# A change to a kernel

A Trainium2 kernel in Tile. Each change is traced through the code before it is run; then its result is given, and at the end why.

## The inputs

From the reference program:

~~~python
D_MODEL = 1024
BATCH = 1
SEQ = 1024
DEPTH = 1
CTX_LEN = 256
GRID_W = 64
EPS = 1e-6
ATT_HEADS = 8
ATT_KV_HEADS = 2
ATT_GROUP = ATT_HEADS // ATT_KV_HEADS
ATT_HEAD_DIM = 64
WINDOW = 128
ATT_BLOCK = 128
ROPE_BASE = 10000.0
ROPE_AXIS_DIM = ATT_HEAD_DIM // 2
ML_HEADS = 4
ML_V_DIM = 128
ML_QK_DIM = 64
ML_CHUNK = 64
ML_CONV = 3
ATT_WIDTH = ATT_HEADS * ATT_HEAD_DIM
ATT_KV_WIDTH = ATT_KV_HEADS * ATT_HEAD_DIM
ML_WIDTH = ML_HEADS * ML_V_DIM
ML_QK_WIDTH = ML_HEADS * ML_QK_DIM
ML_GATES = 4 * ML_HEADS
MIX_WIDTH = ATT_WIDTH + ML_WIDTH
FFN_HIDDEN = -(-8 * D_MODEL // (3 * 256)) * 256
COLS = (ATT_WIDTH, ATT_KV_WIDTH, ATT_KV_WIDTH, ML_QK_WIDTH, ML_QK_WIDTH, ML_WIDTH, ML_WIDTH, ML_GATES)
IN_WIDTH = sum(COLS)
SPLIT_AT = tuple(sum(COLS[:i + 1]) for i in range(len(COLS) - 1))
kernel_name = 'hymba_style_mlstm_swa_sandwich_adaln_block'
_drawn_inputs = setup_inputs
def setup_inputs(seed: int = 0) -> dict:
    key = jax.random.key(seed)
    ks = jax.random.split(key, 20)
    nrm = lambda k, shape, s: jax.random.normal(k, shape, jnp.float32) * s
    fgt = jnp.linspace(3.0, 6.0, ML_HEADS, dtype=jnp.float32)
    zh = jnp.zeros((ML_HEADS,), jnp.float32)
    gate_base = jnp.concatenate([zh, fgt, zh, fgt])
    return {
        'x': nrm(ks[0], (BATCH, SEQ, D_MODEL), 1.0),
        'c': nrm(ks[1], (BATCH, D_MODEL), 1.0),
        'ctx': nrm(ks[2], (BATCH, CTX_LEN, D_MODEL), 1.0),
        'c_ctx': nrm(ks[3], (D_MODEL,), 1.0),
        'w_ada': nrm(ks[4], (DEPTH, D_MODEL, 6 * D_MODEL), 0.5 * D_MODEL ** -0.5),
        'b_ada': nrm(ks[5], (DEPTH, 6 * D_MODEL), 0.02),
        'g_pre_mix': 1.0 + nrm(ks[6], (DEPTH, D_MODEL), 0.05),
        'w_in': nrm(ks[7], (DEPTH, D_MODEL, IN_WIDTH), D_MODEL ** -0.5),
        'w_conv_qk': nrm(ks[8], (DEPTH, ML_CONV, 2 * ML_QK_WIDTH), ML_CONV ** -0.5),
        'b_gates': gate_base[None, :] + nrm(ks[9], (DEPTH, ML_GATES), 0.1),
        'attn_sink': nrm(ks[10], (DEPTH, ATT_HEADS), 0.5),
        'g_mlstm_out': 1.0 + nrm(ks[11], (DEPTH, ML_WIDTH), 0.05),
        'w_out': nrm(ks[12], (DEPTH, MIX_WIDTH, D_MODEL), MIX_WIDTH ** -0.5),
        'g_post_mix': 1.0 + nrm(ks[13], (DEPTH, D_MODEL), 0.05),
        'g_pre_ffn': 1.0 + nrm(ks[14], (DEPTH, D_MODEL), 0.05),
        'w_ffn_in': nrm(ks[15], (DEPTH, D_MODEL, 2 * FFN_HIDDEN), D_MODEL ** -0.5),
        'w_ffn_out': nrm(ks[16], (DEPTH, FFN_HIDDEN, D_MODEL), FFN_HIDDEN ** -0.5),
        'g_post_ffn': 1.0 + nrm(ks[17], (DEPTH, D_MODEL), 0.05),
    }
def setup_inputs(seed=0):
    import zlib
    import numpy as np
    out = dict(_drawn_inputs(seed))
    spreads = {}
    factors = {'g_pre_mix': 2.849,
     'attn_sink': 64.0,
     'g_mlstm_out': 4.108,
     'g_post_mix': 3.656,
     'g_pre_ffn': 2.853,
     'g_post_ffn': 3.802}
    for name, (base, spread) in spreads.items():
        noise = np.random.default_rng([zlib.crc32(name.encode()), seed]).standard_normal(out[name].shape)
        drawn = base * np.exp(spread * noise) if base else spread * noise
        out[name] = __import__('jax').numpy.asarray(drawn.astype(out[name].dtype))
    for name, factor in factors.items():
        out[name] = (out[name] * factor).astype(out[name].dtype)
    return out
~~~

## The kernel

This version passes the check below. Parts that the changes do not touch are left out, as marked.

~~~python
from contextlib import ExitStack
import numpy as np
import concourse.bacc as bacc
import concourse.bass as bass
import concourse.tile as tile
from concourse import mybir
from concourse.bass_utils import run_bass_kernel_spmd
F32 = mybir.dt.float32
F32R = mybir.dt.float32r
AF = mybir.ActivationFunctionType
ALU = mybir.AluOpType
PSUM = bass.MemoryType.PSUM
# ... lines 13 to 19 left out
NC_ = L // P
# ... lines 21 to 39 left out
def body(tc, x, ctx, xtr, vecs, bcv, bada, gqm, gqf, wada, wmod, wsq, wt, wout, wfi, wfo,
# ... lines 41 to 114 left out
    Vc = vp[1].tile([P, NC_, 4, 129], F32, name="Vc")
# ... lines 116 to 164 left out
    def prep_c(i, parts=(0, 1)):
        xt, r = xts[i], st[:, 10 + i:11 + i]
        if 1 not in parts:
            pin(act.activation(hraw[i].rearrange("p a b -> p (a b)"), xt, AF.Square, accum_out=st[:, i:i + 1]))
            pin(act.activation(r, st[:, i:i + 1], AF.Sqrt, bias=epst, scale=1.0 / D))
            return
        if 0 not in parts:
            pin(dve.reciprocal(r, r))
            pin(pool.tensor_scalar(xt, xt, r, 1.0, MUL, MUL))
            return
        q = act.activation(xt if i >= XT else hraw[i].rearrange("p a b -> p (a b)"), xt, AF.Square, accum_out=st[:, i:i + 1])
        if i:
            pin(q)
        pin(act.activation(r, st[:, i:i + 1], AF.Sqrt, bias=epst, scale=1.0 / D))
        q = dve.reciprocal(r, r)
        if i <= ET:
            pin(q)
        if i < XT:
            q = pool.tensor_scalar(xt, xt, r, 1.0, MUL, MUL)
            if i <= ET:
                pin(q)
    pts = {}
    def prep_t(i, keep=False, parts=(0, 1)):
        xt = xts[i]
        if i >= XT:
            pts[i] = pa.tile([P, 4, P], F32, name="pt", tag="tp", bufs=2)[:, 0]
            pe.matmul(pts[i], st[:, 10 + i:11 + i].broadcast_to([P, P]), ident, start=True, stop=True)
            return
        for b in parts:
            pt = pa.tile([P, 4, P], F32, name="pt", tag="tp", bufs=2)
            for k in range(4):
                kk = 4 * b + k
                t = pe.transpose(pt[:, k, :], xt[:, kk * P:(kk + 1) * P], ident)
                if keep:
                    pin(t)
            pts.setdefault(i, []).append(pt)
    raw2 = {}
    def prep_m(i):
        if i not in pts:
            prep_t(i)
# ... lines 205 to 235 left out
    def ld(t):
        for z in t.split():
            if z[0] == "x":
                chain(prep_l, int(z[1:]))
            elif z[0] == "m":
                chain(wm_load, int(z[1]), int(z[2]))
            else:
                chain(wq_load, int(z[1]))
# ... lines 244 to 253 left out
    def mod_t(q):
        pcl[q] = pa.tile([P, 4, P], F32, name=f"pcol{q}", tag="gx" if q < 2 else "tp", bufs=2)
        for k in range(4):
            pin(pe.transpose(pcl[q][:, k, :], rr[:, k * P:(k + 1) * P], ident))
# ... lines 258 to 260 left out
        o = hs_[:, :, :, f]
        t = bb[:, :, f].rearrange("p s (o k) -> p s o k", o=1).broadcast_to([P, 2, 2, 2])
        for g in range(4):
            pin(dve.tensor_tensor(o, pv_[:, g, :, 0:2], t, ADD))
            t = o
        pin(dve.tensor_tensor(scol[:, :, f], scol[:, :, f],
                              vec[:, VGPM + 2 * q:VGPM + 2 * q + 2].rearrange("p (o k) -> p o k", o=1).broadcast_to([P, 2, 2]), MUL))
    def w_(q):
        b, k = q // 2, 2 * (q % 2)
        w = wraw[q % 2]
        return ((w1h[b][:, k:k + 2], w1l[b][:, k:k + 2], w[:, 0:544].rearrange("p (k n) -> p k n", k=2)),
                (w2h[b][:, k:k + 2], w2l[b][:, k:k + 2], w[:, 544:1312].rearrange("p (k n) -> p k n", k=2)))
    def w_hi(q):
        for h_, l_, w in w_(q):
            pin(act.copy(h_, w))
    def w_lo(q, i):
        h_, l_, w = w_(q)[i]
        pin(dve.tensor_tensor(l_, w, h_.bitcast(F32), SUB))
    def t_cp(i, b, e):
        o = hraw[i][:, 4 * b:4 * b + 4]
        pin(act.copy(o, pts[i][b]) if e is act else dve.tensor_copy(o, pts[i][b]))
    def hpart(t, i, q):
        return t[q // 2][:, 2 * (q % 2):2 * (q % 2) + 2, i * P:(i + 1) * P]
    def h_ts(i, q):
        for k in (2 * q, 2 * q + 1):
            pin(dve.tensor_scalar(hraw[i][:, k], hraw[i][:, k], scol[:, 0, k:k + 1], hcol[:, 0, k:k + 1], MUL, ADD))
    def h_hi(i, q):
        pin(act.copy(hpart(hh, i, q), hraw[i][:, 2 * q:2 * q + 2]))
    def h_lo(i, q):
        pin(dve.tensor_tensor(hpart(hl, i, q), hraw[i][:, 2 * q:2 * q + 2], hpart(hh, i, q).bitcast(F32), SUB))
    sps = {}
    def sq(i, q, mid=None):
        if not q:
            sps[i] = [pa.tile([P, 512], F32, name=f"slab{i}{j}", tag="mm" if i < 2 else "gx", bufs=4 if i < 2 else 2)[:, :n]
                      for j, n in ((0, 272), (1, 384))]
        b, k0 = q // 2, 2 * (q % 2)
        (a1, l1), (a2, l2) = ((w1h[b], w1l[b]), (w2h[b], w2l[b]))
        A, B = sps[i]
        n = 0
        for w, o, lo_, f, e in ((a1, A, 0, 1, 0), (a2, B, 0, 1, 0), (l1, A, 0, 0, 0), (a1, A, 1, 0, 1), (a2, B, 1, 0, 0), (l2, B, 0, 0, 1)):
            for k in (k0, k0 + 1):
                h_ = (hl if lo_ else hh)[b][:, k, i * P:(i + 1) * P]
                r = pin(pe.matmul(o, h_, w[:, k], start=bool(f) and not q and k == k0, stop=bool(e) and q == 3 and k > k0))
                n += 1
                if mid and n == 6:
                    mid()
        return r.ins
    dve.tensor_copy(bb[:, 0], bcol(0))
    dve.tensor_scalar(bb[:, 1], bcol(1), 1.0, None, ADD)
    ld("x0 m00 m01 m02 m03 w0 x1 m10 m11 m12 m13 w1 x2")
    warm(20)
    prep_c(0)
    pr_mm(0, 0)
    prep_t(0, True)
    t_cp(0, 0, act)
    t_cp(0, 1, dve)
    warm(3)
    pr_mm(0, 1)
    ld("m20 m21 m22 m23")
    mod_row(0)
    warm(2)
    mod_t(0)
    w_hi(0)
    mod_col(0)
    warm(6)
    h_ts(0, 0)
    h_hi(0, 0)
    w_lo(0, 0)
    h_lo(0, 0)
    w_lo(0, 1)
    ld("w2")
    sq(0, 0)
    prep_c(1)
    pr_mm(1, 0)
    warm(1)
    prep_t(1, True)
    t_cp(1, 0, act)
    h_ts(1, 0)
    h_hi(1, 0)
    t_cp(1, 1, dve)
# ... lines 341 to 347 stand in the diff
    mod_col(1)
    h_ts(0, 1)
    h_hi(0, 1)
# ... lines 351 to 357 stand in the diff
    h_hi(1, 1)
    h_lo(1, 1)
    pr_mm(2, 0)
    sq(1, 1)
    prep_t(2, True)
    t_cp(2, 0, act)
    h_ts(2, 0)
    h_hi(2, 0)
    pr_mm(2, 1)
    mod_row(2)
    h_ts(2, 1)
    h_hi(2, 1)
    t_cp(2, 1, act)
    h_lo(2, 0)
    h_lo(2, 1)
    sq(2, 0, lambda: mod_t(2))
    w_hi(2)
    mod_col(2)
    h_ts(0, 2)
    h_hi(0, 2)
    w_lo(2, 0)
    h_lo(0, 2)
    w_lo(2, 1)
    sq(2, 1)
    h_ts(1, 2)
# ... lines 383 to 410 stand in the diff
            sl = slice(i * P, (i + 1) * P)
            return hh[b][:, k, sl], hl[b][:, k, sl]
        sl = slice((i - NT) * P, (i - NT + 1) * P)
        return ch[b][:, k, sl], cl[b][:, k, sl]
    def slab(i, n, wh, wl):
        ps = pa.tile([P, 512], F32, name="slab", tag="mm", bufs=4)
        for kt in range(KT):
            b, k = kt // 4, kt % 4
            mm3(ps[:, :n], hop(i, kt), (wh[b][:, k], wl[b][:, k]), kt == 0, kt == KT - 1)
        return ps
    def vrow(i):
        return V[:, i] if i < NT else Vc[:, i - NT]
    def s1(i):
        s1_out(i, slab(i, 272, w1h, w1l))
    def s1_out(i, ps):
        sf = i + 2 if i < NT else i - NT
        sb = 9 - i if i < NT else 1 - (i - NT)
        dve.tensor_tensor(G[:, 0:2, sf, :], ps[:, 0:8].rearrange("p (k h) -> p k h", h=4),
                          bcr[:, 0:8].rearrange("p (k h) -> p k h", h=4), ADD)
        dve.tensor_tensor(G[:, 2:4, sb, :], ps[:, 8:16].rearrange("p (k h) -> p k h", h=4),
                          bcr[:, 8:16].rearrange("p (k h) -> p k h", h=4), ADD)
        act.copy(av[:, i], ps[:, 16:144].rearrange("p (g v) -> p g v", v=64))
        act.copy(vrow(i)[:, 0, 0:128], ps[:, 144:272])
    NI = NT + NC_
    NFILL = 3
    s2ps = {}
    def s2(i, bs=(0, 1)):
        if 0 in bs:
            s2ps[i] = pa.tile([P, 512], F32, name="slab", tag="mm", bufs=4)
        for b in bs:
            for k in range(4):
                mm3(s2ps[i][:, :384], hop(i, 4 * b + k), (w2h[b][:, k], w2l[b][:, k]), 4 * b + k == 0, 4 * b + k == 7)
        if 1 in bs:
            act.copy(vrow(i)[:, 1:4, 0:128], s2ps.pop(i)[:, 0:384].rearrange("p (h v) -> p h v", v=128))
    chain(lambda: dma(bcr, bcast(bcv)))
    for i in range(ET):
        sqe = sq(i, 3)
        s1_out(i, sps[i][0])
        act.copy(vrow(i)[:, 1:4, 0:128], sps[i][1].rearrange("p (h v) -> p h v", v=128))
        if not i:
            prep_b(3)
        if i == 1:
            prep_t(4, True)
    chain(prep_l, 5)
    chain(lambda: dma(cst, const))
    prep_c(5)
    ch += [R(i, f"ch{i}", (4, L), F32R) for i in range(2)]
    cl += [R(2 + i, f"cl{i}", (4, L), F32R) for i in range(2)]
    for i in range(ET, NI):
        if i + 3 < NI:
            chain(prep_l, i + 3)
            chain(lambda: dma(hraw[i + 3], xtr[i + 3 - XT]))
            prep_c(i + 3)
        if i + 1 < NI:
            prep_b(i + 1)
        with tc.issue_after(sqe) if i < ET + 2 else ExitStack():
            s1(i)
            if i < ET + 2:
                s2(ET, (i - ET,))
        if i == 4:
            for m_, c_ in ((mF, up), (mB, lw)):
                pin(dve.tensor_scalar(m_, c_, -1.0, -NEG, ADD, MUL))
    def gates():
        g0, g1 = R(4, "g0", (D,)), R(5, "g1", (D,))
        tm, lf, b, u, cm, aa = (g0[:, P * i:P * i + P] for i in range(6))
        rr = g0[0:1, 768:1024].rearrange("p (i d s h) -> p i d s h", i=2, d=2, h=4)
        v = [g1[:, 192 * i:192 * i + 192] for i in range(2)]
        mr = g1[0:1, 384:512].rearrange("p (d s h) -> p d s h", d=2, h=4)
        bl, m = g1[:, 512:514], g1[:, 514:518]
        for d in range(2):
            f = G[:, 2 * d + 1].rearrange("p s h -> p (s h)")
            dve.scalar_tensor_tensor(tm[:, d * 64:d * 64 + 64], f, -1.0, f, MUL, MIN)
        act.activation(tm, tm, AF.Exp)
        act.activation(tm, tm, AF.Ln, bias=one)
        for d in range(2):
            f = G[:, 2 * d + 1].rearrange("p s h -> p (s h)")
            dve.scalar_tensor_tensor(lf[:, d * 64:d * 64 + 64], f, 0.0, tm[:, d * 64:d * 64 + 64], MIN, SUB)
        pg = pa.tile([P, 2, P], F32, name="pg", tag="gx", bufs=2)
        for d in range(2):
            r = slice(d * 64, d * 64 + 64)
# ... lines 491 to 680 left out
    def v_of(d, s_):
        if s_ < 2:
            return Vc[:, s_ if d == 0 else 1 - s_]
# ... lines 684 to 938 left out
    def ml_norm(n):
        hs = hss[n][0]
        sq = qa.tile([P, 4], F32, name="sq", tag="sq", bufs=2)
        for h in range(4):
            junk = qa.tile([P, P], mybir.dt.bfloat16, name="junk", tag="junk")
            act.activation(junk, hs[:, h], AF.Square, accum_out=sq[:, h:h + 1])
        act.activation(sq, sq, AF.Ln, bias=epst, scale=1.0 / 128)
        act.activation(sq, sq, AF.Exp, scale=-0.5)
        pool.tensor_tensor(hs, hs, hcast(sq), MUL)
# ... lines 948 to 1861 left out
~~~

## The check

Each version is built for the chip and then run in the instruction-level simulator with its race detector on. The run must end, and the outputs must be finite and agree with the reference within bounds. A version can fail by a data race, a semaphore race, a deadlock, NaN or inf, wrong values, a read of memory that it has not written, or a refusal by the build. The simulator fills memory that was never written with NaN and refuses most reads of bytes that still belong to an earlier tile. Tile gives a tile its slot at its first write; tiles of one tag take their slots in the order in which the code first writes them, while other ready work may be reordered; a deadlock over slots is found when the kernel is built.

## Change 1, to the kernel above

~~~diff
--- before.py
+++ after.py
@@ -341,7 +341,7 @@
     h_lo(1, 0)
     warm(3)
     pr_mm(1, 1)
-    ld("m30 m31 m32")
+    ld("m30 m31 x3 m32")
     mod_row(1)
     sq(1, 0, lambda: mod_t(1))
     w_hi(1)
@@ -351,7 +351,7 @@
     w_lo(1, 0)
     h_lo(0, 1)
     w_lo(1, 1)
-    ld("w3 m33 x3 x4")
+    ld("w3 m33 x4")
     sq(0, 1)
     prep_c(2)
     h_ts(1, 1)
@@ -383,28 +383,28 @@
     h_hi(1, 2)
     h_lo(1, 2)
     pr_mm(3, 0)
+    sq(0, 2)
     h_ts(2, 2)
     h_hi(2, 2)
     h_lo(2, 2)
-    sq(0, 2)
+    prep_c(3, (0,))
     w_hi(3)
+    prep_c(3, (1,))
     w_lo(3, 0)
     w_lo(3, 1)
     pool.memset(V[:, :, :, 128:129], 1.0)
-    pool.memset(Vc[:, :, :, 128:129], 1.0)
+    sq(1, 2)
     pr_mm(3, 1)
     mod_row(3)
-    sq(1, 2, lambda: mod_t(3))
+    prep_c(4, (0,))
+    sq(2, 2, lambda: mod_t(3))
     mod_col(3)
-    prep_c(3)
+    prep_c(4, (1,))
+    prep_t(3, True)
     for i in range(ET):
         h_ts(i, 3)
         h_hi(i, 3)
         h_lo(i, 3)
-        if i < 2:
-            prep_c(4, (i,))
-    sq(2, 2)
-    prep_t(3, True)
     def hop(i, kt):
         b, k = kt // 4, kt % 4
         if i < NT:
~~~

### Trace

1. Hunks in diff order.
- Hunk 1: the `x3` load is issued inside `"m30 m31 x3 m32"`. It touches the `xts[3]` buffer and the DMA chain.
- Hunk 2: `x3` leaves `"w3 m33 x4"`. Same chain.
- Hunk 3a: `sq(0, 2)` moves ahead of the `h_ts/h_hi/h_lo(2, 2)` trio. It touches PE order, slabs `sps[0]` (tag `mm`), and `hh`/`hl[1]`.
- Hunk 3b: `prep_c(3)` is split into `(0,)` and `(1,)` around `w_hi(3)`. It touches `hraw[3]`, `st[:, 3]`, `st[:, 13]` and `xts[3]`.
- Hunk 3c: `pool.memset(Vc[:, :, :, 128:129], 1.0)` is deleted, and `sq(1, 2)` stands in its place.
- Hunk 3d: `prep_c(4, (0,))` and `(1,)` leave the loop and stand around `sq(2, 2)`, which now carries `mod_t(3)` as its middle call (tag `tp`).
- Hunk 3e: `prep_t(3, True)` moves before the `for i in range(ET)` loop (tag `tp`, 2 slots). The loop loses its `if i < 2` part and the later `sq(2, 2)`.

2. Loads. Are all loads still issued once? Before: m30 m31 m32 w3 m33 x3 x4. After: m30 m31 x3 m32 w3 m33 x4. The sets are equal. The first visible reader of `xts[3]` is the Square in `prep_c(3, (0,))`, later in the code than the load. The body of `prep_l` is left out, so whether it reuses a slot cannot be formed; `xts[0]` was last read by `prep_t(0, True)`, well before either position.

3. `sq` calls for q=2. Is each slab accumulated exactly once? After the change: `sq(0, 2)`, `sq(1, 2)`, `sq(2, 2, lambda: mod_t(3))`, one each for i=0, 1, 2. `start=bool(f) and not q and k == k0` is false for q=2, so none clears written-bits. `stop` needs q == 3. For q=2: b=1, k0=0, so k runs 0, 1, on `hh[1][:, 0:2, i*128:(i+1)*128]`. For i=1 those are written by `h_hi(1, 2)` and `h_lo(1, 2)`, just above. For i=2, `h_hi(2, 2)` and `h_lo(2, 2)` stand before `sq(2, 2)`. For i=0, `h_hi(0, 2)` and `h_lo(0, 2)` are in the earlier printed text, as are `w_hi(2)`, `w_lo(2, 0)` and `w_lo(2, 1)`. The operands are ready; moving the calls changes only PE order.

4. Does `w_hi(3)` disturb `sq(1, 2)`? `w_(3)` gives b=1, k=2, so it writes `w1h[1][:, 2:4]`; the q=2 matmuls read k=0, 1. Raw weights come from `wraw[1]`, not `wraw[0]`. The regions are disjoint.

5. The split `prep_c(3)`. Part `(0,)` takes the branch `if 1 not in parts`: Square of `xts[3]` into `hraw[3]` with the sum in `st[:, 3:4]`, then Sqrt into `st[:, 13:14]`. Part `(1,)` takes `if 0 not in parts`: reciprocal on VectorE, then the scaling `pool.tensor_scalar(xt, xt, r, ...)`. That is the full path's work for an index below XT, and 3 must be below XT since `prep_t(3, True)` is followed by `prep_b(3)` as for the other transposed rows; XT's value itself is on a left-out line. The scaling is in SBUF, legal for GpSimd. `prep_t(3)` comes after it and reads the scaled `xts[3]`.

6. `prep_c(4, (0,))` now writes `hraw[4]` before `h_ts(0, 3)`. Could `hraw[4]` share bytes with `hraw[0]`? The old place, after the i=0 trip, already excluded a clash with `hraw[1]` and `hraw[2]`, whose last reads follow it. Sharing with `hraw[0]` would, if both were views of one tile, destroy its chunks 6 and 7 before `h_ts(0, 3)`. The allocation of `hraw` is on left-out lines. The printed code indexes it per block and never re-tiles it, so nothing printed supports the clash; it remains open as a small risk.

7. Slots of tag `tp`, bufs=2. `mod_t(3)` takes one, read by `mod_col(3)`. `prep_t(3, True)` then takes two, for b=0 and b=1. The first can use the other slot once `prep_t(2)`'s, `mod_t(2)`'s and `pr_mm(3, ...)`'s readers (`t_cp(2, ...)`, `mod_col(2)`, `mod_row(3)`) are done; the second waits for `mod_col(3)`. Is that a cycle? `mod_col(3)` needs only the `mod_t(3)` transposes, which PE issues in the middle of `sq(2, 2)`, before `prep_t(3)`. No VectorE instruction of `mod_col(3)` needs `pts[3]`. The pair is then held until `prep_b(3)`, after `sq(0, 3)` and its copies; `sq(0..2, 3)` takes no `tp` slot, since the slabs were created at q=0. `prep_t(4, True)` at i=1 comes after `prep_b(3)`. No wait closes on itself.

8. `mod_t(3)` reads `rr` after `mod_row(3)`, which precedes `sq(2, 2)`. `mod_col(3)` follows directly and feeds `h_ts(i, 3)` in the loop, so `scol` and `hcol` for chunks 6 and 7 are ready.

9. The deleted memset. Who writes `Vc[:, :, :, 128:129]` now? `Vc` is `[P, NC_, 4, 129]`. Printed writers go through `vrow(i)`, with `Vc[:, i - NT]` for i ≥ NT:
- `act.copy(vrow(i)[:, 0, 0:128], ps[:, 144:272])` covers head 0, columns 0 to 127.
- `act.copy(vrow(i)[:, 1:4, 0:128], s2ps.pop(i)...)` covers heads 1 to 3, columns 0 to 127.
Neither touches column 128. With CTX_LEN=256 there are 2 context blocks × 4 heads = 8 such columns per partition. `pool.memset(V[:, :, :, 128:129], 1.0)` remains but addresses a different tensor: `vrow` and `v_of` choose between V and Vc. So all 8 columns lose their only printed writer.

10. Is column 128 read? `v_of(d, s_)` returns `Vc[:, s_ ...]` for `s_ < 2`, whole rows of 4 × 129. The appended column of ones yields the mLSTM normaliser sum beside the 128 values. The consuming matmuls are on left-out lines, but the 129 width and the old ones fill exist only for that read. In both directions the first two steps are the context blocks, so the read is met at the start of the recurrence. Those bytes were never written under this tile; the simulator holds NaN there, or refuses them if an earlier tile owned them. A semaphore does not help, as there is no producer to wait for.

11. Weighing. The load moves, the `sq` order, the split of `prep_c(3)` and the `tp` slots close. `hraw[4]` is unresolved but unlikely. The missing fill of Vc's column 128 is independent of schedule and comes from plain absence of a writer in the printed lines. The forecast is a read of never-written memory; NaN in the normaliser and outputs would be its consequence. Only an unseen second fill of Vc could save the version.

Verdict before the run: it reads memory that it has not written, or goes out of bounds (chance of passing: 5 in 100).

### Result

The version read memory that it had not written, or went out of bounds.

~~~text
RuntimeError: Attempt to read data for sbuf tensor Vc_88 (id: 20) accessed memory that's partially uninitialized
~~~

## Trying a fix

Step 9 found this fault: the message's sbuf tensor `Vc_88` is the tile `Vc`, and "partially uninitialized" fits its column 128, which lost its printed fill while columns 0 to 127 keep theirs. A repair has to restore that fill of ones before the first read, beside the fill of `V`.

~~~diff
--- before.py
+++ after.py
@@ -394,4 +394,5 @@
     w_lo(3, 1)
     pool.memset(V[:, :, :, 128:129], 1.0)
+    pool.memset(Vc[:, :, :, 128:129], 1.0)
     sq(1, 2)
     pr_mm(3, 1)
~~~

The fill again writes all 8 columns of `Vc` per partition, and Tile orders it before the later reads, so the uninitialized read should be gone. It needs no new tile or space. The remaining risk is a fault the first one hid: the earlier `prep_c(4, (0,))` write to `hraw[4]`, whose allocation is left out. The build and the run got past slot assignment, which weighs for passing. Chance of passing: 90 in 100.

The patched version passed the check.

The pass confirms that the added line supplies column 128, and it cures the fault: the column gets its ones, with Tile ordering the fill before the reads. The patched version was not run on a chip. Of change 1 it gives up only the deletion of that fill. The rest of the change passed together, so no part of it is proven alone.

## Why change 1 failed

The check decides the case: it fills memory that was never written with NaN, and a version fails by reading memory that it has not written. Semaphores and program order cannot help where no instruction writes. Before the change, `pool.memset(Vc[:, :, :, 128:129], 1.0)` protected the column. The reader is likely a consumer of `v_of`, on left-out lines.

A chip would likely be harmed too (not run): no printed line puts 1.0 there, so the read would take whatever SBUF held.

The trace in hindsight. The forecast was right, for the right cause. Step 9 decided it by listing the writers, and its counts recount correctly. Step 10's use of the column as a normaliser sum, and its consuming matmuls, rest on left-out lines; the message confirms only a read of `Vc`. Step 7's claim about `mod_col(3)` rests partly on left-out lines, as do step 2 on `prep_l` and step 6 on `hraw`. Step 5's ground for 3 lying below XT does not prove it, since the loop calls `prep_b(i + 1)` for every later block; the value of XT is on a left-out line. The patched version keeps the load moves, the `sq` order, the split `prep_c` calls and the earlier `prep_t(3, True)`, so under this check the `hraw[4]` doubt and the slot question are settled. The NaN in outputs that step 11 named as the consequence was not seen: the run stopped at the refused read.

To carry over. When a change drops an initialising write, list every remaining writer of that tensor with the range it covers and compare these with the ranges that are read; a similar fill of a sibling tensor does not cover it.
